# A change to a kernel

A Trainium2 kernel in raw Bass. Each change is traced through the code before it is run; then its result is given, and at the end why.

## The inputs

From the reference program:

~~~python
D_MODEL = 1024
BATCH = 1
SEQ = 256
DEPTH = 1
CHUNK = 64
Q_BLOCK = 128
EPS = 1e-6
FOX_HEADS = 4
FOX_DIM = 128
GDN_HEADS = 4
GDN_DK = 128
GDN_DV = 128
GDN_CONV = 4
SB_HEADS = 4
SB_DIM = 128
MEM_TOKENS = 256
MEM_HEADS = 4
MEM_DIM = 128
D_FF = 2816
FFN_CONV = 3
N_BRANCH = 3
FOX_W = FOX_HEADS * FOX_DIM
GDN_KW = GDN_HEADS * GDN_DK
GDN_VW = GDN_HEADS * GDN_DV
SB_W = SB_HEADS * SB_DIM
MEM_W = MEM_HEADS * MEM_DIM
IN_SPLITS = (
    FOX_W, FOX_W, FOX_W, FOX_HEADS,
    GDN_KW, GDN_KW, GDN_VW, GDN_HEADS, GDN_HEADS, GDN_VW,
    SB_W, SB_W, SB_W,
    N_BRANCH * D_MODEL,
)
N_IN = sum(IN_SPLITS)
RET_WIDTH = D_MODEL // 2
RET_HEADS = 4
RET_HEAD_DIM = RET_WIDTH // RET_HEADS
CONV_WIDTH = D_MODEL - RET_WIDTH
CONV_GROUPS = 8
CONV_K = 3
MIX_WIDTH = RET_WIDTH + CONV_WIDTH
IN_COLS = 4 * RET_WIDTH + 3 * CONV_WIDTH
CHUNK_2 = 128
ROPE_BASE = 10000.0
N_GROUPS = 8
EXPERTS_PER_GROUP = 8
N_EXPERTS = N_GROUPS * EXPERTS_PER_GROUP
TOP_K = 2
MOE_BLOCK = 128
def setup_inputs(seed=0):
    out = dict(first_inputs(seed))
    for name, value in second_inputs(seed + 1).items():
        if name != "x":
            out[name + "_2"] = value
    return out
def setup_inputs(seed=0):
    import zlib
    import numpy as np
    out = dict(_drawn_inputs(seed))
    spreads = {}
    factors = {'fox_qnorm': 5.192,
     'fox_knorm': 7.632,
     'gdn_onorm': 3.56,
     'gate_bias': 8.0,
     'norm_xq': 8.0,
     'norm_mem': 8.0,
     'mq_norm': 8.0,
     'mk_norm': 8.0,
     'ffn_conv_b': 4.565,
     'ret_gn_w_2': 5.577,
     'norm2_w_2': 3.207,
     'router_g_b_2': 8.0,
     'router_e_b_2': 8.0,
     'final_norm_w_2': 2.845}
    for name, (base, spread) in spreads.items():
        noise = np.random.default_rng([zlib.crc32(name.encode()), seed]).standard_normal(out[name].shape)
        drawn = base * np.exp(spread * noise) if base else spread * noise
        out[name] = __import__('jax').numpy.asarray(drawn.astype(out[name].dtype))
    for name, factor in factors.items():
        out[name] = (out[name] * factor).astype(out[name].dtype)
    return out
~~~

## The kernel

This version passes the check below. Parts that the changes do not touch are left out, as marked.

~~~python
from contextlib import ExitStack
import numpy as np
import concourse.bass as bass
from concourse import mybir
ALU = mybir.AluOpType
ACT = mybir.ActivationFunctionType
F32 = mybir.dt.float32
I32 = mybir.dt.int32
BF16 = mybir.dt.bfloat16
F32R = mybir.dt.float32r
AX = mybir.AxisListType.X
P = 128
T = 256
TT = T // P
D = 1024
DC = D // P
# ... lines 17 to 20 left out
E = 64
CAP = 32
GROUP = 4
NG = E // GROUP
MAXPASS = T // CAP
# ... lines 26 to 29 left out
SLOT = 4096
UNIT = 2048
RAW = 5
HIGH = 3
def columns(*parts):
    at, n = {}, 0
    for name, width in parts:
        at[name] = slice(n, n + width)
        n += width
    return at, n
C1, NC1 = columns(("ident", P), ("ones", 256), ("inv1024", P), ("eps", 1), ("before", P), ("slots", CAP),
                  ("outranks", E), ("steps", MAXPASS - 1),
                  ("inv128", P), ("tri", P), ("fox_mask", 384), ("sb_neg", 384), ("sb_mask", 384), ("chunk_mask", P),
                  ("levels", P * len(LEVELS)), ("sel", H * 256), ("negsel", H * P), ("reset", T))
C1_EARLY = C1["inv128"].start
C2, NC2 = columns(("rot", P), ("cosq", T), ("sinq", T), ("cosk", T), ("sink", T), ("decay", H * 384))
SM, NSM = columns(("norm_mix", DC), ("norm_xq", DC), ("norm_mem", DC), ("norm_ffn", DC), ("norm1", DC),
                  ("norm2", DC), ("final", DC), ("fox_q", 1), ("fox_k", 1), ("gdn_o", 1), ("mq", 1), ("mk", 1),
                  ("ret_gn", H), ("gate_b", 3 * DC), ("gdn_conv", 48), ("ffn_conv", 6 * FC), ("ffn_b", 2 * FC),
                  ("conv2", 12), ("rows", 3))
# ... lines 50 to 54 left out
for _j in range(FC // 2):
    UNITS += [f"U{_c}" for _c in (2 * _j + 2, 2 * _j + 3) if _c < FC] + [f"D{_j}"]
# ... lines 57 to 59 left out
ORDER = {name: n for n, name in enumerate(UNITS)}
def program(nc, c1_in, c2_in, sm_in, rb_in, x_in, mem_in, dense_in, rows_w_in, router_w_in, final_w_in, experts_in, out):
    with ExitStack() as ctx:
        sems = {}
        def sem(name):
            if name not in sems:
                sems[name] = ctx.enter_context(nc.semaphore(name))
            return sems[name]
        WORDS = 57128
        arena_at = -(-nc.sbuf_base // 32) * 32
# ... lines 70 to 76 stand in the diff
            assert at + int(np.prod(shape)) <= WORDS, (name, at, shape)
            t = nc.alloc_sbuf_tensor_at(name, [P, *shape], dtype, offset=arena_at + 4 * at)
            return t[(slice(None),) * (1 + len(shape))]
        def rounded(name, at, *shape):
            return placed(name, at, shape, F32R)
        def carve(stage, at, *parts):
            tensors = {}
            for name, *shape in parts:
                tensors[name] = placed(f"{stage}_{name}", at, shape)
                at += int(np.prod(shape))
            return tensors, at
        A, FREE = carve("a", 0, ("gdn_qk", H, 2, T), ("gdn_v", H, T), ("kd", 2 * H, 2, P), ("k_in", 2 * H, P),
                        ("k_tail", 2 * H, P), ("eg", H, T))
        RING = FREE
        raw = carve("w", RING, ("raw", RAW, UNIT))[0]["raw"]
        w_low = rounded("w_low", RING, RAW, UNIT)
# ... lines 93 to 101 stand in the diff
                      ("sb_q", H, T), ("sb_k", H, T), ("sb_v", TT, 512), ("gz", H, T), ("v_in", 2 * H, P),
                      ("state", H, P), ("s", 2, 384), ("pt", 2, 384), ("vnew", 512), ("rows", 6, T), ("tok", TT, 24), ("st", 32), ("rows_w", DC, ROWS_W))
        A.update(AB)
        A["tmp"] = carve("a", _ - DC * ROWS_W, ("tmp", 512))[0]["tmp"]
        A["h"] = carve("a", LATE, ("h", DC, T))[0]["h"]
# ... lines 107 to 112 left out
        CHUNK_ROWS = tuple(slice(c * CHUNK, (c + 1) * CHUNK) for c in range(2))
        A["gsb"] = half(sq[:, 4:8, :].rearrange("p a b -> p (a b)"), 512)
        A["tmp2"] = carve("a", LATE, ("tmp2", 4, 512))[0]["tmp2"]
        W4 = H * T
        ya = rounded("ya_high", LATE + 2 * W4, H, T), rounded("ya_low", LATE + 3 * W4, H, T)
        yc = rounded("yc_high", LATE + 5 * W4, H, T), rounded("yc_low", LATE + 6 * W4, H, T)
        yb = rounded("yb_high", LATE + 9 * W4, H, T), rounded("yb_low", LATE + 8 * W4, H, T)
        M_G = LATE + 4 * W4
        m_gained = rounded("m_gained_high", M_G, DC, T), rounded("m_gained_low", M_G + DC * T, DC, T)
        warm_zero = placed("warm_zero", M_G + 2 * DC * T, (P,), BF16)
        A["mixed"] = carve("a", 0, ("mixed", DC, T))[0]["mixed"]
        mixed = rounded("mixed_high", 3 * W4, DC, T), rounded("mixed_low", 5 * W4, DC, T)
        M, _ = carve("m", LATE, ("mem", DC, T), ("hm_hi", DC, T), ("hm_lo", DC, T), ("q", H, T), ("k", H, T), ("v", TT, 512),
                     ("s", 2, 512), ("pt", 2, 512), ("st", 32), ("sq", H, T), ("sq_q", H, T))
        mem_raw = placed("mem_raw", LATE + 2 * W4, (DC, T))
        mem_sq = placed("mem_sq", LATE + 5 * W4, (DC, T))
        hm = rounded("hm_high", LATE + 2 * W4, DC, T), rounded("hm_low", LATE + 4 * W4, DC, T)
        ym = rounded("ym_high", LATE + 6 * W4, H, T), rounded("ym_low", LATE + 7 * W4, H, T)
        F, _ = carve("f", LATE + DC * T, ("y", 3, 2, T), ("sa", 3, T), ("act", 2, T), ("act_hi", 4, T), ("act_lo", 4, T),
                     ("ym", 5, T), ("g_hi", DC, T), ("g_lo", DC, T), ("up", 2, 2, T))
        F_G = LATE + 8 * W4
        act_high, act_low = rounded("act_high", F_G - 13 * T, 4, T), rounded("act_low", F_G - 9 * T, 4, T)
        f_gained = rounded("f_gained_high", F_G, DC, T), rounded("f_gained_low", F_G + DC * T, DC, T)
        R, _ = carve("r", LATE, ("cat", DC, T), ("q", H, T), ("k", H, T), ("kraw", H, T), ("v", TT, 512), ("qraw", H, T),
                     ("g", H, T), ("gb", H, T), ("gc", H, T), ("pt", 2, 384))
        R_AT = {nm: LATE + DC * T + n * W4 for n, nm in enumerate(("q", "k", "kraw", "v", "qraw", "g", "gb", "gc", "pt"))}
        R["c2"] = carve("r", 0, ("c2", NC2))[0]["c2"]
        v_sums = carve("r", NC2, ("v_sums", 8))[0]["v_sums"]
        cat = rounded("cat_high", LATE + 2 * W4, DC, T), rounded("cat_low", LATE + 4 * W4, DC, T)
        R_G = LATE + DC * T + 6 * W4
        R_END = -(-_ // 8) * 8
        r_gained = rounded("r_gained_high", R_G, DC, T), rounded("r_gained_low", R_END, DC, T)
        X, X_END = carve("x", LATE, ("lg", TT, 72), ("one_g", TT, 8), ("el", TT, E), ("r", TT, 64),
                     ("gate", TT, E), ("member", TT, E), ("rank", TT, E), ("htok", TT, D), ("s", TT, GROUP * CAP),
                     ("sg", TT, GROUP * P), ("xt", DC, P), ("sil", P), ("act", P), ("actT", P), ("yb", T),
                     ("scat", T), ("count", 80))
        X["zero"] = placed("x_zero", X_END, (P,), BF16)
        X_END += P // 2
        X["router_w"] = carve("x", X_END + 3 * SLOT, ("router_w", DC, 72))[0]["router_w"]
        sq_last = half(X["htok"][:, 0, 0:2 * T])
        tok_w = carve("y", 0, ("w", D))[0]["w"]
        tok_sq = carve("y", H_AT + 2 * DC * T, ("sq", TT, 4, T))[0]["sq"]
        tok_out = carve("y", H_AT, ("out", TT, D))[0]["out"]
        tok_st = X["r"].rearrange("p a b -> p (a b)")
# ... lines 157 to 163 stand in the diff
        ident = C("ident")
        class Banks:
            def __init__(self, name, banks):
# ... lines 167 to 192 left out
                eng.sem_inc(sem(f"{self.name}_empty{self.units[unit] % len(self.banks)}"), 1)
            def emptied(self, ins, unit):
                ins.then_inc(sem(f"{self.name}_empty{self.units[unit] % len(self.banks)}"), 1)
        proj = Banks("proj", (0, 1, 2, 3))
        aux = Banks("aux", (4, 5, 6, 7))
        GU_BANK = (6, 4)
# ... lines 199 to 218 stand in the diff
        def loaded(name):
            n = place(name)
            return sem(f"unit_loaded{n}"), 16 * (1 + len([u for u in UNITS[:ORDER[name]] if place(u) == n]))
        WEIGHT_PIECES = {UNITS[0]: 4, UNITS[1]: 2}
# ... lines 223 to 243 left out
        block = ctx.enter_context(nc.Block())
        @block.tensor
        def _(pe):
# ... lines 247 to 254 left out
            def chunk_of(pair, *at):
                return [v[(slice(None), *at)] for v in pair]
# ... lines 257 to 326 left out
            def unit_in_pieces(name, steps):
                n, at = ORDER[name], DC // WEIGHT_PIECES[name]
                ps = half(proj.fill(pe, name))
                w = [v.rearrange("p (k n) -> p k n", k=DC) for v in (high(name), low(name))]
                for k in range(DC):
                    if k in steps:
                        steps[k]()
                    if k % at == 0:
                        pe.wait_ge(sem("w_low"), pieces(n) - WEIGHT_PIECES[name] + k // at + 1)
# ... lines 336 to 342 left out
            pe.wait_ge(sem("consts_loaded"), 16)
# ... lines 344 to 346 left out
            pe.wait_ge(sem("late_consts_loaded"), 48)
            ps = aux.fill(pe, "rows")
            for k in range(DC):
                last = mm(ps[0:ROWS_W, 0:T], A["rows_w"][:, k, :], A["h"][:, k, :], start=(k == 0), stop=(k == DC - 1))
            aux.filled(last, "rows")
# ... lines 352 to 358 left out
            pe.wait_ge(sem("late_consts_loaded"), 48)
            pe.wait_ge(sem("gdn_rows"), 1)
            for unit_name, rows_of in (("tok", ((0, 64), (1, 64))), ("tok_beta", ((2, 32),))):
                ps = aux.fill(pe, unit_name)
                for t in range(TT):
                    for j, (row, base) in enumerate(rows_of):
                        o = (len(rows_of) * t + j) * H
                        last = mm(ps[:, o:o + H], A["rows"][base:base + H, row, t * P:(t + 1) * P],
                                  ident[base:base + H, base:base + H], start=True, stop=True)
# ... lines 368 to 370 left out
            for t in range(TT):
                last = mm(ps[:, t * H:(t + 1) * H], A["rows"][0:H, 3, t * P:(t + 1) * P], ident[0:H, 0:H],
# ... lines 373 to 628 left out
            down_ps = [half(aux.fill(pe, f"down{b}")) for b in range(4)]
            def down(j):
                w = parts(f"D{j}", 2)
                ends = j == FC // 2 - 1
                steps = [(c, n) for c in range(2) for n in range(DC)]
                for c, n in sorted(steps, key=lambda step: step[1] // 2) if ends else steps:
# ... lines 635 to 639 left out
                    if ends and c == 1 and n % 2:
                        aux.filled(last, f"down{n // 2}")
                    elif not ends and n == DC - 1:
                        last.then_inc(sem("ffn_act_used"), 1)
                done[f"D{j}"] = aux.full("down3") if ends else (sem("ffn_act_used"), 2 * j + 2)
            up(2); up(3)
            up(4); down(0)
            up(5); down(1)
            for c in range(4, FC, 2):
# ... lines 649 to 651 left out
                down(c // 2)
# ... lines 653 to 770 left out
            ps = aux.fill(pe, "count")
            mm(ps[:, 0:E], C("ones", n=P), X["member"][:, 0, :], start=True, stop=False)
            aux.filled(mm(ps[:, 0:E], C("ones", n=P), X["member"][:, 1, :], start=False, stop=True), "count")
# ... lines 774 to 777 left out
                              X["s"][:, t, :], start=(t == 0), stop=(t == TT - 1))
                return last
# ... lines 780 to 798 stand in the diff
                                  expert_gu(j, k)[:, :, s * P:(s + 1) * P], start=(k == 0), stop=(k == DC - 1))
# ... lines 800 to 806 stand in the diff
                    gather_pair(1)
                    aux.wait_empty(pe, "rank")
                else:
                    for c in range(DC):
                        last = gather(c, 4 + c // 4, c % 4)
                        if c == 3:
                            last.then_inc(sem("xt_lo"), 1)
# ... lines 814 to 824 stand in the diff
                        last = nc.tensor.transpose(psum[:, 7, 256 + t * P:256 + (t + 1) * P],
                                                   X["sg"][:, t, j * P:(j + 1) * P], ident)
# ... lines 827 to 843 stand in the diff
                        for s in range(4):
# ... lines 845 to 854 stand in the diff
            last.then_inc(sem("moe_done"), 1)
        @block.scalar
        def _(act):
            chain = [0]
            ac = nc.scalar.activation
            def link(ins):
                chain[0] += 1
                ins.then_inc(sem("act_chain"), 1)
                act.wait_ge(sem("act_chain"), chain[0])
            warmed = [0]
            def warm(function):
                n = warmed[0]
                ac(warm_out[0:1, n:n + 1], c1[0:1, C1["eps"]], function)
# ... lines 868 to 878 left out
            def mean_root(name):
                act.wait_ge(*aux.full(f"ms_{name}"))
                ps = psum[:, aux.banks[aux.units[f"ms_{name}"] % len(aux.banks)], :]
                link(ac(sq[:, 0, :], ps[:, T:2 * T], ACT.Sqrt, scale=1.0 / (32 * D), bias=C("eps")))
# ... lines 883 to 908 left out
            act.dma_start(sm, sm_in).then_inc(sem("small_loaded"), 16)
# ... lines 910 to 913 left out
            def first_high(name, q):
                n = UNIT // WEIGHT_PIECES[name]
# ... lines 916 to 931 left out
            act.wait_ge(sem("consts_loaded"), 16)
# ... lines 933 to 938 left out
            for nm, first in (("gq", 0), ("gk", H), ("gv", 2 * H)):
                for u in range(2):
                    if nm == "gv":
                        ps = half(proj.wait(act, f"{nm}{u}"))
                    else:
                        ahead({"gq": "gv1", "gk": f"gz{u}"}[nm], 0)
                        act.wait_ge(sem("up_scaled"), first // 2 + u + 1)
                        ps = A[f"fox_{nm[1]}"][:, 2 * u:2 * u + 2, :]
                    for i in range(2):
                        ch = first + 2 * u + i
# ... lines 949 to 951 left out
            ps = aux.wait(act, "rows")
            rw = A["rows"]
            ac(rw[0:H, 4, :], ps[0:H, 0:T], ACT.Abs, bias=S_("rows", 0, 0, H))
            ac(rw[64:64 + H, 4, :], ps[64:64 + H, 0:T], ACT.Abs, bias=S_("rows", 2, 64, H))
            link(ac(rw[32:32 + H, 2, :], ps[32:32 + H, 0:T], ACT.Sigmoid))
            ac(rw[0:H, 4, :], rw[0:H, 4, :], ACT.Exp, scale=-1.0)
            ac(A["st"][64:64 + H, 30:31], S_("rows", 1, 64, H), ACT.Exp)
# ... lines 959 to 1036 left out
            def solve_evac(lv, c):
                ps = aux.wait(act, f"x{lv}{c}")
                rows = CHUNK_ROWS[c]
# ... lines 1040 to 1193 left out
            def tap(c):
                if c == 5 or c >= 6 and c % 2 == 0:
                    ahead(f"D{c // 2 - 2}")
# ... lines 1197 to 1217 left out
            ahead(f"D{FC // 2 - 2}")
# ... lines 1219 to 1221 left out
            ahead(f"D{FC // 2 - 1}")
# ... lines 1223 to 1301 left out
            ac(X["count"][:, 20:22], ps[:, 0:2], ACT.Sqrt, bias=C("eps")).then_inc(sem("n2_root"), 1)
            act.wait_ge(sem("n2_factor"), 1)
            def keep_htok(hf):
                for t in range(TT):
                    ps = proj.wait(act, f"htok{t}{hf}")
                    ac(X["htok"][:, t, hf * 512:(hf + 1) * 512], ps, ACT.Copy,
                       scale=X["count"][:, 22 + t:23 + t]).then_inc(sem("htok"), 1)
# ... lines 1309 to 1312 left out
            for t in range(TT):
                last = ac(X["r"][:, t, 8:16], X["lg"][:, t, 0:8], ACT.Exp, bias=X["r"][:, t, 1:2],
                          scale=X["count"][:, 22 + t:23 + t], accum_out=X["r"][:, t, 2:3])
            last.then_inc(sem("router_exp"), 1)
            act.wait_ge(sem("expert_max"), 1)
            for t in range(TT):
                last = ac(X["r"][:, t, 40:48], X["r"][:, t, 32:40], ACT.Exp, bias=X["r"][:, t, 4:5],
                          scale=X["count"][:, 22 + t:23 + t])
# ... lines 1321 to 1331 left out
            def group_pass(i, first=False):
                if not first:
                    act.wait_ge(sem("xt_lo"), i + 2)
                    ac(X["xt"][:, 0:4, :], half(psum[:, 4, :], P), ACT.Copy).then_inc(sem("xt_lo_kept"), 1)
                for j in range(GROUP):
                    q = i * GROUP + (j + 1)
                    act.wait_ge(sem("gate_up"), q + 3)
                    ac(X["sil"], psum[:, GU_BANK[j % 2], 0:P], ACT.Silu).then_inc(sem("e_silu"), 1)
                    act.wait_ge(sem("scatter"), q)
                    ac(X["scat"], psum[:, 7, 256:512], ACT.Copy).then_inc(sem("scatter_kept"), 1)
# ... lines 1342 to 1350 stand in the diff
            for t in range(TT):
                last = ac(tok_sq[:, t, :, :], psum[:, 0:4, t * T:(t + 1) * T], ACT.Square, accum_out=tok_st[:, t:t + 1])
            link(last)
            ac(tok_st[:, 2:4], tok_st[:, 0:2], ACT.Sqrt, scale=1.0 / D, bias=C("eps")).then_inc(sem("root_ready"), 1)
        @block.vector
        def _(dve):
            V = nc.vector
            chain = [0]
            def link(ins):
                chain[0] += 1
                ins.then_inc(sem("dve_chain"), 1)
                dve.wait_ge(sem("dve_chain"), chain[0])
# ... lines 1363 to 1414 left out
            def first_low(name, q):
                n = UNIT // WEIGHT_PIECES[name]
# ... lines 1417 to 1439 left out
            def conv(nm, u):
# ... lines 1441 to 1443 left out
                for s in (1, 2, 3):
                    for i in range(2):
                        ch = 2 * n + i
                        o = conv_dst(ch)[:, s:T]
                        ins = V.scalar_tensor_tensor(o, ps[:, i, 0:T - s], S_("gdn_conv", 4 * ch + 3 - s), o,
                                                     ALU.mult, ALU.add)
# ... lines 1450 to 1467 left out
            dve.wait_ge(sem("late_consts_loaded"), 48)
            ps = aux.wait(dve, "rows")
            dve.wait_ge(sem("rows_ln"), 1)
            rw = A["rows"]
            V.tensor_scalar(rw[0:H, 4, :], ps[0:H, 0:T], S_("rows", 0, 0, H), 0.0, ALU.add, ALU.min)
            link(V.tensor_scalar(rw[64:64 + H, 4, :], ps[64:64 + H, 0:T], S_("rows", 2, 64, H), 0.0, ALU.add, ALU.max))
            V.tensor_tensor(rw[0:H, 4, :], rw[0:H, 4, :], rw[0:H, 5, :], ALU.subtract)
            link(V.tensor_tensor(rw[64:64 + H, 4, :], rw[64:64 + H, 4, :], rw[64:64 + H, 5, :], ALU.add))
            aux.emptied(V.tensor_tensor_scan(rw[0:H, 3, :], C("ones", H), rw[0:H, 4, :], 0.0, ALU.mult, ALU.add), "rows")
            link(V.tensor_scalar(rw[64:64 + H, 4, :], rw[64:64 + H, 4, :], A["st"][64:64 + H, 30:31], -1.0, ALU.mult, ALU.mult))
            dve.sem_inc(sem("fox_c"), 1)
            link(V.tensor_tensor_scan(rw[64:64 + H, 0, :], C("reset", H, base=64), rw[64:64 + H, 4, :], 0.0, ALU.mult, ALU.add))
# ... lines 1480 to 1554 left out
            def solve_sub(lv, c, nm):
                ps = aux.wait(dve, f"{nm}{lv}{c}")
                rows = CHUNK_ROWS[c]
# ... lines 1558 to 1799 left out
            for b in range(4):
                ps = aux.wait(dve, f"down{b}")
# ... lines 1802 to 1865 left out
            def conv_taps(u):
                dve.wait_ge(sem("conv_tap"), u + 1)
                for s in (1, 2):
                    for i in range(2):
                        ch = 2 * u + i
                        o = R["cat"][:, H + ch, s:T]
                        last = V.scalar_tensor_tensor(o, R["gc"][:, ch, 0:T - s], S_("conv2", 3 * ch + 2 - s), o,
                                                      ALU.mult, ALU.add)
# ... lines 1874 to 1910 left out
            for i in range(2):
                ps = proj.wait(dve, f"o211_{i}")
                link(V.tensor_tensor(x[:, 6 + i, :], x[:, 6 + i, :], ps[:, 0:T], ALU.add))
# ... lines 1914 to 1920 left out
            V.reciprocal(X["count"][:, 22:24], X["count"][:, 20:22]).then_inc(sem("n2_factor"), 1)
            dve.wait_ge(sem("late_consts_loaded"), 48)
            for t in range(TT):
                ps = aux.wait(dve, f"router{t}")
                last = V.scalar_tensor_tensor(lg[:, t, :], rb, X["count"][:, 20 + t:21 + t], ps[:, 0:72], ALU.mult, ALU.add)
# ... lines 1926 to 1929 left out
            def ahead_of(out, values):
# ... lines 1931 to 1936 left out
                link(V.tensor_reduce(out, pairs, AX, ALU.add))
# ... lines 1938 to 1943 left out
            link(V.tensor_reduce(r[:, :, 32:40], X["el"].rearrange("p t (g e) -> p t e g", e=8), AX, ALU.add))
# ... lines 1945 to 1952 left out
            factor = X["count"][:, 22:24].rearrange("p (a b) -> p a b", b=1)
# ... lines 1954 to 1957 left out
            def ranked(g0, n):
                return V.scalar_tensor_tensor(X["rank"][:, :, g0:g0 + n], half(ps[:, 0:2 * E], E)[:, :, g0:g0 + n], 2.0 * T,
                                              X["member"][:, :, g0:g0 + n], ALU.add, ALU.mult)
            link(ranked(0, GROUP))
# ... lines 1962 to 1965 left out
            placed_at(X["rank"][:, :, 0:GROUP], GROUP).then_inc(sem("placed"), 1)
            link(ranked(GROUP, E - GROUP))
            aux.release(dve, "rank")
            def places(g0):
                for t in range(TT):
                    rk = X["rank"][:, t, bass.ds(g0, GROUP)]
                    last = V.tensor_tensor(half(X["s"][:, t, :], CAP),
                                           C("slots").rearrange("p (a b) -> p a b", a=1).broadcast_to([P, GROUP, CAP]),
                                           rk.rearrange("p (a b) -> p a b", b=1).broadcast_to([P, GROUP, CAP]),
                                           ALU.is_equal)
                last.then_inc(sem("placed"), 1)
            def gated(g0):
                for t in range(TT):
                    gt = X["gate"][:, t, bass.ds(g0, GROUP)]
                    s = X["s"][:, t, :].rearrange("p (a r c) -> p a r c", a=GROUP, r=1).broadcast_to([P, GROUP, 4, CAP])
                    last = V.tensor_tensor(X["sg"][:, t, :].rearrange("p (a r c) -> p a r c", a=GROUP, r=4), s,
                                           gt.rearrange("p (a r c) -> p a r c", r=1, c=1).broadcast_to([P, GROUP, 4, CAP]),
                                           ALU.mult)
                    rk = X["rank"][:, t, bass.ds(g0, GROUP)]
                    last = V.tensor_scalar(rk, rk, -float(CAP), None, ALU.add)
                last.then_inc(sem("places"), 1)
            ps = aux.wait(dve, "count")
            link(V.tensor_reduce(X["count"][:, 0:1], ps[:, 0:E], AX, ALU.max))
# ... lines 1989 to 1996 stand in the diff
            link(V.tensor_tensor(r[:, :, 7:8], r[:, :, 6:7], r[:, :, 2:3], ALU.mult))
            link(V.reciprocal(r[:, :, 7:8], r[:, :, 7:8]))
# ... lines 1999 to 2002 left out
            def group_pass(i, first=False):
                if not first:
                    dve.wait_ge(sem("xt_hi"), i + 2)
                    V.tensor_copy(X["xt"][:, 4:8, :], half(psum[:, 5, :], P)).then_inc(sem("xt_hi_kept"), 1)
                for j in range(GROUP):
# ... lines 2008 to 2014 stand in the diff
                places(g0)
# ... lines 2016 to 2024 stand in the diff
            inverse_root(tok_st[:, 2:4])
            for t in range(TT):
# ... lines 2027 to 2032 left out
        def _(sp):
            for hf in range(2):
                c = slice(hf * DC // 2, (hf + 1) * DC // 2)
                sp.dma_start(x[:, c, :], x_in[:, c, :]).then_inc(sem(f"x_loaded{hf}"), 16)
                c = slice(hf * UNIT // 2, (hf + 1) * UNIT // 2)
                sp.dma_start(raw[:, place(UNITS[0]), c], dense_in[0][:, c]).then_inc(
                    sem("first_half_loaded") if hf == 0 else loaded(UNITS[0])[0], 16)
# ... lines 2040 to 2063 stand in the diff
                    load_early(2, 2000, 4048)
                if n >= RAW:
                    sp.wait_ge(*done[UNITS[n - RAW]])
# ... lines 2067 to 2073 stand in the diff
                    sp.wait_ge(*added(0)(3))
# ... lines 2075 to 2083 stand in the diff
                    load_early(2, EARLY_GU[2] * 1024, 2 * SLOT)
                sp.dma_start(raw[:, place(name), :], dense_in[n]).then_inc(loaded(name)[0], 16)
                if name == "g21":
                    sp.wait_ge(sem("ret_p"), H)
                    load_early(0, 0, EARLY_GU[0] * 1024)
                if name == "o200":
                    sp.wait_ge(sem("ret_o"), H)
                    load_early(2, 4048, EARLY_GU[2] * 1024)
            def load_slot(u):
                raw_at, high_at = UNIT * place(u) - SLOT, UNIT * (ORDER[u] % HIGH)
                assert 0 <= raw_at <= 2 * SLOT - 2 * UNIT
                g = E_W["gu1"].rearrange("p c g f -> p (c g f)")
                load_part(1, raw_at, UNIT, g[:, raw_at:raw_at + UNIT], "gu_loaded1")
# ... lines 2097 to 2113 stand in the diff
            def load_last_slot(i):
                raw_at, n = UNIT * place("o211") - SLOT + i * UNIT // 2, UNIT // 2
                assert ORDER["o211"] % HIGH == 1
                load_part(1, raw_at, n, E_W["gu1"].rearrange("p c g f -> p (c g f)")[:, raw_at:raw_at + n], "gu_loaded1")
                load_part(1, 2 * SLOT + i * n, n, expert_dn[1][:, i, :], "dn_loaded1")
# ... lines 2119 to 2158 stand in the diff
                o = (slice(None), q // 2, slice(q % 2 * 512, (q % 2 + 1) * 512))
                sp.dma_start(out[o], tok_out[o]).then_inc(sem("stored"), 16)
            sp.wait_ge(sem("stored"), 64)
def constants():
    i = np.arange(P)
    c1 = np.zeros((P, NC1), np.float32)
    def put(c, at, name, v):
        c[:, at[name]] = v
    put(c1, C1, "ident", np.eye(P))
    put(c1, C1, "ones", 1.0)
    put(c1, C1, "inv128", 1.0 / P)
    put(c1, C1, "inv1024", 1.0 / D)
    put(c1, C1, "tri", i[:, None] >= i[None, :])
    put(c1, C1, "before", i[:, None] < i[None, :])
    causal = np.where(i[None, :] <= i[:, None], 0.0, NEG)
    put(c1, C1, "fox_mask", np.concatenate([causal, np.zeros((P, P)), causal], 1))
# ... lines 2175 to 2177 left out
    put(c1, C1, "sb_neg", np.where(ok, -1.0, 0.0))
    put(c1, C1, "sb_mask", np.where(ok, 0.0, NEG))
    same = i[:, None] // CHUNK == i[None, :] // CHUNK
    put(c1, C1, "chunk_mask", np.where(same & (i[None, :] >= i[:, None]), 0.0, NEG))
# ... lines 2182 to 2184 left out
    put(c1, C1, "levels", np.concatenate(lv, 1))
    for hd in range(H):
        c1[i % 32 == hd, C1["sel"].start + hd * 256:C1["sel"].start + (hd + 1) * 256] = 1.0
        c1[i % 32 == hd, C1["negsel"].start + hd * P:C1["negsel"].start + (hd + 1) * P] = -1.0
    put(c1, C1, "slots", 2 * T + np.arange(CAP)[None, :])
    n = np.arange(E)
    put(c1, C1, "outranks", np.where(n % 8 < n // 8, 0.0, np.finfo(np.float32).tiny)[None, :])
    put(c1, C1, "reset", (np.arange(T) % CHUNK != 0)[None, :])
    put(c1, C1, "steps", CAP * np.arange(1, MAXPASS)[None, :])
    put(c1, C1, "eps", EPS)
    c2 = np.zeros((P, NC2), np.float32)
    hf = P // 2
# ... lines 2197 to 2214 left out
    return c1, c2
def kernel(**inputs):
# ... lines 2217 to 2222 left out
    def tile(w):
        return w.reshape(-1, P, w.shape[1]).transpose(1, 0, 2)
    c1, c2 = constants()
    sm = np.zeros((P, NSM), f32)
    def put(name, v):
        sm[:, SM[name]] = v
# ... lines 2229 to 2233 left out
    for name, key in (("gdn_conv", "gdn_conv"), ("ffn_conv", "ffn_conv"), ("conv2", "conv_w_2")):
        w = a[key][0]
        put(name, w.reshape(w.shape[0], -1, P).transpose(2, 1, 0).reshape(P, -1))
    r0 = SM["rows"].start
    sm[0:H, r0] = a["fox_fbias"][0]
    sm[64:64 + H, r0 + 1] = a["gdn_a_log"][0]
    sm[64:64 + H, r0 + 2] = a["gdn_dt_bias"][0]
# ... lines 2241 to 2247 left out
    for j, name in enumerate(("ff", "gb", "ga")):
        rows_w[:, :, 32 * j:32 * j + H] = tile(col[name])
    win2, wo2 = a["w_in_2"][0], a["w_o_2"][0]
    dense = np.empty((len(UNITS), P, UNIT), f32)
    def lay(name, w):
        dense[ORDER[name]] = tile(w).reshape(P, UNIT)
        if name == "o211":
            dense[ORDER[name]] = tile(w).reshape(P, DC, 2, P).transpose(0, 2, 1, 3).reshape(P, UNIT)
    def lay_all(name, w, width):
        for u in range(w.shape[1] // width):
# ... lines 2258 to 2260 left out
    for bn, b in enumerate("abc"):
        for hf in range(2):
            lay_all(f"g{b}{hf}", col["gate"][:, bn * D + hf * 512:bn * D + (hf + 1) * 512], 256)
        lay_all(f"o{b}_", a[f"w_o{b}"][0], 512)
    for hf in range(2):
# ... lines 2266 to 2271 left out
    up, dn = a["w_up"][0], a["w_down"][0]
    for c in range(FC):
        lay(f"U{c}", np.concatenate([up[:, c * P:(c + 1) * P], up[:, (FC + c) * P:(FC + c + 1) * P]], 1))
    for j in range(FC // 2):
        lay(f"D{j}", dn[j * 256:(j + 1) * 256])
    for j, name in enumerate(("q2", "k2", "v2", "g2", "gb2", "gc2", "u2")):
        lay_all(name, win2[:, j * 512:(j + 1) * 512], 256)
    router_w = np.ascontiguousarray(tile(np.concatenate(
        [a["router_g_w_2"][0], a["router_e_w_2"][0].transpose(1, 0, 2).reshape(D, E)], 1)))
    rb = np.ascontiguousarray(np.broadcast_to(
        np.concatenate([a["router_g_b_2"][0], a["router_e_b_2"][0].reshape(-1)])[None, :], (P, 72)))
    final_w = np.ascontiguousarray(np.broadcast_to(a["final_norm_w_2"].reshape(1, D), (P, D)).astype(f32))
    experts = np.empty((E, P, 3 * SLOT), f32)
    ev = experts.reshape(E, P, 3, SLOT)
    gub = np.stack([a["w_gate_2"][0], a["w_up_2"][0]], 2).reshape(E, DC, P, 1024).transpose(0, 2, 1, 3)
    ev[:, :, 0] = gub[:, :, 0:4].reshape(E, P, SLOT)
    ev[:, :, 1] = gub[:, :, 4:8].reshape(E, P, SLOT)
    ev[:, :, 2] = a["w_down_2"][0].reshape(E, 4, P, D).transpose(0, 2, 1, 3).reshape(E, P, SLOT)
# ... lines 2290 to 2294 left out
    for name, v in (("c1", c1), ("c2", c2), ("small", sm), ("router_b", rb), ("x_t", features(a["x"])),
# ... lines 2296 to 2298 left out
        args.append(nc.dram_tensor(name, v.shape, mybir.dt.from_np(v.dtype), kind="ExternalInput").ap())
    args.append(nc.dram_tensor("out_t", (P, TT, D), F32, kind="ExternalOutput").ap())
# ... lines 2301 to 2303 left out
    return np.ascontiguousarray(got.transpose(1, 0, 2).reshape(T, D))[None]
~~~

## The check

Each version is built for the chip and then run in the instruction-level simulator with its race detector on. The run must end, and the outputs must be finite and agree with the reference within bounds. A version can fail by a data race, a semaphore race, a deadlock, NaN or inf, wrong values, a read of memory that it has not written, or a refusal by the build. The simulator fills memory that was never written with NaN and refuses most reads of bytes that still belong to an earlier tile. The race detector takes semaphore waits and drains, with what follows from them, as order. Queue order serves between TensorE's matmuls and transposes, except in the row-tile case below; on another engine it does not order a compute instruction's write after an earlier compute instruction's read, whatever the distance. It also counts as data races, when nothing orders them, two engines on one PSUM bank and 32-partition quadrant, reads included; two matmuls from different row tiles of one tiling mode into one bank and quadrant; and two Pool instructions in which different Q7 cores both read or both write the same 16 partitions, the cores being counted from each operand's start partition. A wait on an engine's compute instruction covers its earlier compute instructions. Most reads of SBUF or PSUM bytes last written under another tensor's name are refused, padding included.

## Change 1, to the kernel above

~~~diff
--- before.py
+++ after.py
@@ -70,7 +70,7 @@
         arena = ctx.enter_context(nc.sbuf_tensor("arena", [P, WORDS], F32))
         psum = ctx.enter_context(nc.psum_tensor("psum", [P, 8, 512], F32))
         warm_out = ctx.enter_context(nc.sbuf_tensor("warm_out", [P, 16], F32))
-        n_iter_i = ctx.enter_context(nc.sbuf_tensor("n_iter_i", [P, 1], I32))
+        last_pass_i = ctx.enter_context(nc.sbuf_tensor("last_pass_i", [P, 1], I32))
         def half(v, w=T):
             return v.rearrange("p (a b) -> p a b", b=w)
         def placed(name, at, shape, dtype=F32):
@@ -93,9 +93,10 @@
         w_high = rounded("w_high", RING + RAW * UNIT, HIGH, UNIT)
         RINGS_END = RING + (RAW + HIGH) * UNIT
         assert RINGS_END == 6 * SLOT, RINGS_END
-        B, LATE = carve("all", RINGS_END, ("c1", NC1), ("sm", NSM), ("rb", 72), ("x", DC, T), ("h", DC, T), ("h_lo", DC, T),
+        B, LATE = carve("all", RINGS_END, ("c1", C1_EARLY), ("sm", NSM), ("rb", 72), ("c1_late", NC1 - C1_EARLY),
+                        ("x", DC, T), ("h", DC, T), ("h_lo", DC, T),
                         ("sq", DC, T))
-        c1, sm, rb, x, h, sq = (B[k] for k in ("c1", "sm", "rb", "x", "h", "sq"))
+        c1, c1_late, sm, rb, x, h, sq = (B[k] for k in ("c1", "c1_late", "sm", "rb", "x", "h", "sq"))
         H_AT = LATE - 3 * DC * T
         h_high, h_low = rounded("h_high", H_AT, DC, T), rounded("h_low", H_AT + DC * T, DC, T)
         AB, _ = carve("a", LATE, ("t", 2 * H, P), ("u", 2 * H, P), ("fox_q", H, T), ("fox_k", H, T), ("fox_v", TT, 512),
@@ -157,7 +158,8 @@
         def C(name, rows=P, lo=0, n=None, base=0):
             s = C1[name]
             n = s.stop - s.start if n is None else n
-            return c1[base:base + rows, s.start + lo:s.start + lo + n]
+            at = s.start + lo
+            return c1[base:base + rows, at:at + n] if at < C1_EARLY else c1_late[base:base + rows, at - C1_EARLY:at - C1_EARLY + n]
         def S_(name, i=0, base=0, rows=P):
             c = SM[name].start + i
             return sm[base:base + rows, c:c + 1]
@@ -199,20 +201,23 @@
         E_W, E_END = carve("e", 0, *((f"{nm}{b}", *shape) for b in range(2)
                                  for nm, shape in (("gu", (DC, 2, 512)), ("dn", (4, D)))))
         assert E_END == RINGS_END
-        E_W["gu2"] = carve("e", X_END, ("gu2", DC, 2, 512))[0]["gu2"]
-        E_W["dn2"] = carve("e", H_AT + DC * T, ("dn2", 4, D))[0]["dn2"]
-        E_W["gu3_lo"] = carve("e", RINGS_END + C1_EARLY, ("gu3_lo", DC // 2, 2, 512))[0]["gu3_lo"]
-        E_W["gu3_hi"] = carve("e", H_AT - DC * T, ("gu3_hi", DC // 2, 2, 512))[0]["gu3_hi"]
-        E_W["dn3"] = carve("e", X_END + 2 * SLOT, ("dn3", 4, D))[0]["dn3"]
+        EXPERT = 3 * SLOT
+        EXPERT_AT = (0, EXPERT, X_END, LATE - EXPERT)
+        for j in (2, 3):
+            E_W.update(carve("e", EXPERT_AT[j], (f"gu{j}", DC, 2, 512), (f"dn{j}", 4, D))[0])
+        for j in range(GROUP):
+            E_W[f"all{j}"] = carve("e", EXPERT_AT[j], (f"all{j}", EXPERT))[0][f"all{j}"]
         expert_dn = [E_W[f"dn{j}"] for j in range(GROUP)]
+        GU_PIECES = (2, 5, 4, 1)
+        DN_PIECES = (2, 3, 2, 1)
+        SECOND_PIECES = (5, 2, 2, 3)
+        LOADED_BY = [GU_PIECES[j] + SECOND_PIECES[j] - 1 for j in range(GROUP)]
         EARLY_GU = {0: 3, 2: 5}
         assert NC2 <= EARLY_GU[0] * 1024
         assert X_END + 2000 >= R_AT["gb"] and X_END + 4048 >= R_AT["pt"]
         assert R_END <= X_END + EARLY_GU[2] * 1024 + 304
         def expert_gu(j, k):
-            if j < 3:
-                return E_W[f"gu{j}"][:, k, :, :]
-            return E_W["gu3_lo"][:, k, :, :] if k < DC // 2 else E_W["gu3_hi"][:, k - DC // 2, :, :]
+            return E_W[f"gu{j}"][:, k, :, :]
         LAST = len(UNITS) - 1
         def place(name):
             return (ORDER[name] - LAST - 1) % RAW
@@ -780,19 +785,18 @@
             def gather_pair(q):
                 gather(2 * q, 4 + q % 2, 0)
                 gather(2 * q + 1, 4 + q % 2, 1).then_inc(sem("xt_lo" if q < 2 else "xt_hi"), 1)
-            def gate_up(i, j, first=False):
-                loads = {0: 2 if first else 5, 1: 5, 2: 4, 3: 1}[j]
-                pe.wait_ge(sem(f"gu_loaded{j}"), (i + loads) * 16)
+            def gate_up(i, j, first=False, is_last=False):
+                pe.wait_ge(sem(f"gu_loaded{j}"), 16 * GU_PIECES[j] if first else (i + LOADED_BY[j]) * 16)
                 for k in range(DC):
-                    if first and k % 2 == 0:
+                    if first and j == 0 and k % 2 == 0:
                         if k:
                             gather_pair(k // 2 + 1) if k < DC - 2 else None
                         pe.wait_ge(sem("xt_lo_kept" if k < DC // 2 else "xt_hi_kept"), k // 2 % 2 + 1)
                     elif j == 0 and k == DC // 2:
                         pe.wait_ge(sem("xt_hi_kept"), i + 2)
-                    if j == 3 and k == DC // 2:
+                    if j == 3 and k == DC // 2 and (first or is_last):
                         add_zeros(24)
-                        pe.wait_ge(sem("gu_loaded3_hi"), (i + 2) * 16)
+                        pe.wait_ge(sem("gu_loaded3_hi"), 32 if first else 48)
                     for s in range(4):
                         last = mm(half(psum[32 * s:32 * s + 32, GU_BANK[j % 2], 0:256], P),
                                   X["xt"][:, k, CAP * j:CAP * (j + 1)],
@@ -800,7 +804,7 @@
                     if first and j == 0 and k in (1, 3, 5):
                         last.then_inc(sem("gate_up"), 1)
                 last.then_inc(sem("gate_up"), 1)
-            def group_pass(i, first=False):
+            def group_pass(i, first=False, is_last=False):
                 pe.wait_ge(sem("placed"), i + 1)
                 if first:
                     gather_pair(0)
@@ -814,11 +818,11 @@
                     last.then_inc(sem("xt_hi"), 1)
                     pe.wait_ge(sem("xt_lo_kept"), i + 2)
                 gate_up(i, 0, first)
-                gate_up(i, 1)
+                gate_up(i, 1, first)
                 for j in range(GROUP):
                     q = i * GROUP + (j + 1)
                     if j >= 2:
-                        gate_up(i, j)
+                        gate_up(i, j, first, is_last)
                     if j == 0:
                         pe.wait_ge(sem("places"), i + 1)
                     for t in range(TT):
@@ -827,17 +831,23 @@
                     last.then_inc(sem("scatter"), 1)
                     pe.wait_ge(sem("e_act"), q)
                     nc.tensor.transpose(psum[:, GU_BANK[j % 2], 256:384], X["act"], ident).then_inc(sem("e_turned"), 1)
-                    if j == 3:
+                    in_halves = j == 3 and (first or is_last)
+                    if in_halves:
                         add_zeros(16)
                     pe.wait_ge(sem("e_actT"), q)
                     pe.wait_ge(sem("scatter_kept"), q)
-                    pe.wait_ge(sem(f"dn_loaded{j}"), (i + {0: 2, 1: 3, 2: 2, 3: 1}[j]) * 16)
+                    if first:
+                        pe.wait_ge(sem(f"dn_loaded{j}"), 16 * DN_PIECES[j])
+                    elif in_halves:
+                        pe.wait_ge(sem("dn_loaded3"), 32)
                     for c in range(4):
-                        if j == 3 and c == 2:
-                            pe.wait_ge(sem("dn_loaded3_hi"), (i + 1) * 16)
+                        if in_halves and c == 2:
+                            pe.wait_ge(sem("dn_loaded3_hi"), 16 if first else 32)
                         for s in range(4):
                             last = mm(psum[32 * s:32 * s + 32, 7, 0:256], X["actT"][:, CAP * c:CAP * (c + 1)],
                                       expert_dn[j][:, c, s * T:(s + 1) * T], start=(c == 0), stop=(c == 3))
+                        if first and j == 0 and c < 3:
+                            last.then_inc(sem("down"), 1)
                     last.then_inc(sem("down"), 1)
                     pe.wait_ge(sem("e_y"), q)
                     for t in range(TT):
@@ -845,10 +855,11 @@
                             last = mm(psum[:, s, t * T:(t + 1) * T], X["scat"][32 * s:32 * s + 32, t * P:(t + 1) * P],
                                       X["yb"][32 * s:32 * s + 32, :], start=False, stop=False, skip_group_check=True)
             group_pass(0, True)
-            pe.wait_ge(sem("n_iter"), 1)
-            n_iter = pe.value_load(n_iter_i[0:1, 0:1], min_val=NG, max_val=NG * MAXPASS)
-            with pe.Fori(1, n_iter) as i:
+            pe.wait_ge(sem("last_pass"), 1)
+            last_pass = pe.value_load(last_pass_i[0:1, 0:1], min_val=NG - 1, max_val=NG * MAXPASS - 1)
+            with pe.Fori(1, last_pass) as i:
                 group_pass(i)
+            group_pass(last_pass, is_last=True)
             for b in range(4):
                 last = mm(psum[:, b, 0:2], X["zero"][:, 0:P], X["zero"][:, 0:2], start=False, stop=True,
                           skip_group_check=True)
@@ -1342,9 +1353,9 @@
                     act.wait_ge(sem("e_turned"), q)
                     ac(X["actT"], psum[:, GU_BANK[j % 2], 256:384], ACT.Copy).then_inc(sem("e_actT"), 1)
             group_pass(0, True)
-            act.wait_ge(sem("n_iter"), 1)
-            n_iter = act.value_load(n_iter_i[0:1, 0:1], min_val=NG, max_val=NG * MAXPASS)
-            with act.Fori(1, n_iter) as i:
+            act.wait_ge(sem("last_pass"), 1)
+            last_pass = act.value_load(last_pass_i[0:1, 0:1], min_val=NG - 1, max_val=NG * MAXPASS - 1)
+            with act.Fori(1, last_pass + 1) as i:
                 group_pass(i)
             warm(ACT.Sqrt)
             act.wait_ge(sem("moe_done"), 1)
@@ -1989,8 +2000,8 @@
             link(V.tensor_scalar(X["count"][:, 8:8 + MAXPASS - 1], C("steps"), X["count"][:, 0:1], float(NG),
                                  ALU.is_lt, ALU.mult))
             link(V.tensor_reduce(X["count"][:, 1:2], X["count"][:, 8:8 + MAXPASS - 1], AX, ALU.add))
-            link(V.tensor_scalar(X["count"][:, 1:2], X["count"][:, 1:2], float(NG), None, ALU.add))
-            V.tensor_copy(n_iter_i[:, :], X["count"][:, 1:2]).then_inc(sem("n_iter"), 1)
+            link(V.tensor_scalar(X["count"][:, 1:2], X["count"][:, 1:2], float(NG - 1), None, ALU.add))
+            V.tensor_copy(last_pass_i[:, :], X["count"][:, 1:2]).then_inc(sem("last_pass"), 1)
             dve.wait_ge(sem("router_exp"), 2)
             link(V.tensor_tensor(r[:, :, 40:48], r[:, :, 40:48], r[:, :, 56:64], ALU.mult))
             link(V.tensor_reduce(r[:, :, 6:7], r[:, :, 40:48], AX, ALU.add))
@@ -2008,7 +2019,7 @@
                     q = i * GROUP + (j + 1)
                     dve.wait_ge(sem("e_silu"), q)
                     V.tensor_tensor(X["act"], X["sil"], psum[:, GU_BANK[j % 2], P:2 * P], ALU.mult).then_inc(sem("e_act"), 1)
-                    dve.wait_ge(sem("down"), q)
+                    dve.wait_ge(sem("down"), q + 3)
                     V.tensor_copy(X["yb"], psum[:, 7, 0:256]).then_inc(sem("e_y"), 1)
                 g0 = ((i + 1) % NG) * GROUP
                 dve.wait_ge(sem("places"), i + 1)
@@ -2016,9 +2027,9 @@
                 dve.wait_ge(sem("placed"), i + 2)
                 gated(g0)
             group_pass(0, True)
-            dve.wait_ge(sem("n_iter"), 1)
-            n_iter = dve.value_load(n_iter_i[0:1, 0:1], min_val=NG, max_val=NG * MAXPASS)
-            with dve.Fori(1, n_iter) as i:
+            dve.wait_ge(sem("last_pass"), 1)
+            last_pass = dve.value_load(last_pass_i[0:1, 0:1], min_val=NG - 1, max_val=NG * MAXPASS - 1)
+            with dve.Fori(1, last_pass + 1) as i:
                 group_pass(i)
             dve.wait_ge(sem("moe_done"), 1)
             dve.wait_ge(sem("final_w_loaded"), 16)
@@ -2040,24 +2051,15 @@
             def load_part(e, at, n, dst, landed):
                 sp.dma_start(dst, experts_in[bass.ds(e, 1), :, at:at + n].rearrange("a p w -> p (a w)")
                              ).then_inc(sem(landed), 16)
-            def load_gate_up(e, j):
-                load_part(e, 0, 2 * SLOT, E_W[f"gu{j}"].rearrange("p c g f -> p (c g f)"), f"gu_loaded{j}")
             def load_early(j, at, to):
                 load_part(j, at, to - at, E_W[f"gu{j}"].rearrange("p c g f -> p (c g f)")[:, at:to], f"gu_loaded{j}")
-            def load_gate_up3(e, nm):
-                load_part(e, SLOT * (nm == "gu3_hi"), SLOT, E_W[nm].rearrange("p c g f -> p (c g f)"),
-                          "gu_loaded3" if nm == "gu3_lo" else "gu_loaded3_hi")
-            def load_down(e, j):
-                if j < 3:
-                    load_part(e, 2 * SLOT, SLOT, expert_dn[j].rearrange("p c d -> p (c d)"), f"dn_loaded{j}")
-                    return
-                for hf, landed in enumerate(("dn_loaded3", "dn_loaded3_hi")):
-                    load_part(e, 2 * SLOT + hf * UNIT, UNIT,
-                              expert_dn[j][:, 2 * hf:2 * hf + 2, :].rearrange("p c d -> p (c d)"), landed)
+            def load_down_half(e, hf, landed):
+                load_part(e, 2 * SLOT + hf * UNIT, UNIT,
+                          expert_dn[e][:, 2 * hf:2 * hf + 2, :].rearrange("p c d -> p (c d)"), landed)
             for n, name in enumerate(UNITS):
                 if n == RAW:
                     sp.dma_start(A["rows_w"], rows_w_in).then_inc(sem("late_consts_loaded"), 16)
-                    sp.dma_start(c1[:, C1_EARLY:], c1_in[:, C1_EARLY:]).then_inc(sem("late_consts_loaded"), 16)
+                    sp.dma_start(c1_late, c1_in[:, C1_EARLY:]).then_inc(sem("late_consts_loaded"), 16)
                     sp.dma_start(rb, rb_in).then_inc(sem("late_consts_loaded"), 16)
                 if name == "o211":
                     sp.wait_ge(sem("cat"), H)
@@ -2067,7 +2069,7 @@
                 if n == 0:
                     continue
                 if n == 2:
-                    sp.dma_start(c1[:, 0:C1_EARLY], c1_in[:, 0:C1_EARLY]).then_inc(sem("consts_loaded"), 16)
+                    sp.dma_start(c1, c1_in[:, 0:C1_EARLY]).then_inc(sem("consts_loaded"), 16)
                 if n == ORDER["oa_1"] + RAW:
                     sp.dma_start(mem_raw, mem_in).then_inc(sem("mem_loaded"), 16)
                 if name == "U4":
@@ -2075,9 +2077,9 @@
                     sp.dma_start(R["c2"], c2_in).then_inc(sem("c2_loaded"), 16)
                     sp.dma_start(X["router_w"], router_w_in).then_inc(sem("c2_loaded"), 16)
                 if name == "U12":
-                    load_down(3, 3)
+                    load_part(2, 2 * SLOT, SLOT, expert_dn[2].rearrange("p c d -> p (c d)"), "dn_loaded2")
                 if name == "U16":
-                    load_gate_up3(3, "gu3_lo")
+                    load_early(3, 0, SLOT)
                 if name == "U20":
                     load_early(0, EARLY_GU[0] * 1024, 2 * SLOT)
                 if n == ORDER["k21"] + RAW:
@@ -2097,17 +2099,14 @@
                 if high_at == 0:
                     load_part(1, 3 * UNIT, UNIT, g[:, 3 * UNIT:], "gu_loaded1")
                 else:
-                    load_down_half(1, high_at // UNIT - 1)
-            def load_down_half(e, hf):
-                load_part(e, 2 * SLOT + hf * UNIT, UNIT, expert_dn[e][:, 2 * hf:2 * hf + 2, :].rearrange("p c d -> p (c d)"),
-                          f"dn_loaded{e}")
+                    load_down_half(1, high_at // UNIT - 1, "dn_loaded1")
             sp.wait_ge(*done["g21"])
-            load_down_half(2, 0)
-            load_down_half(0, 0)
+            load_down_half(3, 0, "dn_loaded3")
+            load_down_half(0, 0, "dn_loaded0")
             sp.wait_ge(sem("cat"), 2 * H)
             load_early(2, 0, 2000)
             sp.wait_ge(*done["o200"])
-            load_down_half(0, 1)
+            load_down_half(0, 1, "dn_loaded0")
             for u in ("o201", "o210"):
                 sp.wait_ge(*done[u])
                 load_slot(u)
@@ -2119,40 +2118,47 @@
             sp.wait_ge(*proj.full("o211_0"))
             load_last_slot(0)
             sp.wait_ge(sem("sq_read"), 1)
-            load_down_half(2, 1)
+            load_down_half(3, 1, "dn_loaded3_hi")
             sp.wait_ge(*done["o211"])
             load_last_slot(1)
-            g = E_W["gu3_hi"].rearrange("p c g f -> p (c g f)")
+            g = E_W["gu3"].rearrange("p c g f -> p (c g f)")
             sp.wait_ge(*proj.full(f"htok{TT - 1}1"))
-            load_part(3, SLOT + UNIT, UNIT, g[:, UNIT:], "gu_loaded3_hi")
+            load_part(3, SLOT + UNIT, UNIT, g[:, SLOT + UNIT:], "gu_loaded3_hi")
             sp.wait_ge(sem("x_kept"), 4)
-            load_part(3, SLOT, UNIT, g[:, 0:UNIT], "gu_loaded3_hi")
-            def load_next(e, i, j):
-                sp.wait_ge(sem("gate_up"), i * GROUP + j)
-                if j < 3:
-                    load_gate_up(e, j)
-                else:
-                    load_gate_up3(e, "gu3_lo")
-                    load_gate_up3(e, "gu3_hi")
-                sp.wait_ge(sem("down"), i * GROUP + (j - 3))
-                load_down(e, j)
-            g = E_W["gu0"].rearrange("p c g f -> p (c g f)")
+            load_part(3, SLOT, UNIT, g[:, SLOT:SLOT + UNIT], "gu_loaded3_hi")
+            def load_second(j, at, to):
+                load_part(GROUP + j, at, to - at, E_W[f"all{j}"][:, at:to], f"gu_loaded{j}")
             for q in range(4):
                 sp.wait_ge(sem("gate_up"), q + 1)
-                load_part(GROUP, q * UNIT, UNIT, g[:, q * UNIT:(q + 1) * UNIT], "gu_loaded0")
+                load_second(0, q * UNIT, (q + 1) * UNIT)
             sp.wait_ge(sem("gate_up"), GROUP + 1)
-            load_gate_up(GROUP + 1, 1)
+            load_second(1, 0, 2 * SLOT)
             for j in range(2):
-                sp.wait_ge(sem("down"), j + 1)
-                load_down(GROUP + j, j)
+                sp.wait_ge(sem("down"), j + 4)
+                load_second(j, 2 * SLOT, EXPERT)
             for j in range(2, GROUP):
-                load_next(GROUP + j, 1, j)
-            sp.wait_ge(sem("n_iter"), 1)
-            n_iter = sp.value_load(n_iter_i[0:1, 0:1], min_val=NG, max_val=NG * MAXPASS)
-            with sp.Fori(2, n_iter) as i:
+                sp.wait_ge(sem("gate_up"), GROUP + j)
+                if j == 3:
+                    load_second(3, 0, SLOT)
+                load_second(j, SLOT if j == 3 else 0, 2 * SLOT)
+                sp.wait_ge(sem("down"), j + 4)
+                load_second(j, 2 * SLOT, EXPERT)
+            def load_expert(i, j):
+                sp.wait_ge(sem("down"), i * GROUP + j)
+                load_part(sp.snap((i % NG) * GROUP + j), 0, EXPERT, E_W[f"all{j}"], f"gu_loaded{j}")
+            sp.wait_ge(sem("last_pass"), 1)
+            last_pass = sp.value_load(last_pass_i[0:1, 0:1], min_val=NG - 1, max_val=NG * MAXPASS - 1)
+            with sp.Fori(2, last_pass) as i:
                 for j in range(GROUP):
-                    load_next(sp.snap((i % NG) * GROUP + j), i, j)
-            sp.wait_ge(sem("gate_up"), n_iter * GROUP + 3)
+                    load_expert(i, j)
+            for j in range(GROUP - 1):
+                load_expert(last_pass, j)
+            sp.wait_ge(sem("down"), last_pass * GROUP + 3)
+            e = sp.snap((last_pass % NG) * GROUP + 3)
+            for at, n, landed in ((0, SLOT, "gu_loaded3"), (SLOT, SLOT, "gu_loaded3_hi"), (2 * SLOT, UNIT, "dn_loaded3"),
+                                  (2 * SLOT + UNIT, UNIT, "dn_loaded3_hi")):
+                load_part(e, at, n, E_W["all3"][:, at:at + n], landed)
+            sp.wait_ge(sem("gate_up"), last_pass * GROUP + (GROUP + 3))
             sp.dma_start(tok_w, final_w_in).then_inc(sem("final_w_loaded"), 16)
             for q in range(4):
                 sp.wait_ge(sem("result"), q + 1)
~~~

### Trace

1. Hunks in order.
 - `n_iter_i` becomes `last_pass_i`, [P,1] int32, same size.
 - `B` is carved as `c1` (C1_EARLY), `sm`, `rb`, `c1_late`, then x, h, h_lo, sq. The total is unchanged.
 - `C()` picks `c1` or `c1_late`.
 - Each expert becomes one 12288-word span: at 0, 12288, X_END and LATE-12288. Names `gu{j}`, `dn{j}` and `all{j}` overlap there. New tuples `GU_PIECES`, `DN_PIECES`, `SECOND_PIECES`, `LOADED_BY`.
 - PE `gate_up`: new waits on `gu_loaded{j}` and `gu_loaded3_hi`.
 - PE `group_pass`: new waits on `dn_loaded{j}` in the first pass; three extra `down` increments; the last pass is peeled.
 - ACT and DVE: loop bounds and the `down` wait, now q+3.
 - DVE: `count` column computes last_pass, seeded with NG-1.
 - SP: `load_gate_up`, `load_gate_up3`, `load_down` and `load_next` go; `load_down_half` with a named semaphore, `load_second`, `load_expert` and a split last load come in; U12 and U16 loads are retargeted.

2. Layout of `c1_late`. Without levels, its width is 128+128+384*3+128+1024+512+256 = 3328. Six levels give 4096. Expert 3 starts at LATE-12288, which is 4096 words before `x`. Could it overwrite `rb`, read later by the router? The old `gu3_lo` took 4096 words from C1_EARLY at U16. A late part shorter by 128 would have hit `sm` words 0..127, including `norm2` and `ret_gn` used after U16. So the late part has at least 4096 words, and `rb`, now below it, is untouched. `gu3` covers the late constants, x and h; `dn3` covers h_lo and sq. The upper half of `gu3` and `dn3` are on the bytes that the old `gu3_hi` and `dn2` tensors used, so the retargeted half loads keep the old `g21` and `sq_read` gates. Closed.

3. Writers of `c1_late`: `sp.dma_start(c1_late, c1_in[:, C1_EARLY:])` with `late_consts_loaded`. `ident`, `ones`, `eps` and `steps` stand before `inv128`, so they stay in `c1`. Matching shapes; closed.

4. First-pass gate/up counts.
 - gu0: `load_early(0, 3072, 8192)` and `load_early(0, 0, 3072)`: 2 pieces, wait 32. Agrees.
 - gu1: `load_slot("o201")` and `load_slot("o210")` give one raw piece each. ORDER["o211"] % 3 is 1, so o210 has high_at 0 and adds the 3*UNIT piece. `load_last_slot(0)` and `(1)` add two. Total 5, wait 80. Agrees.
 - gu2: (2000,4048), (5120,8192), (4048,5120), (0,2000): 4, wait 64. Agrees.
 - gu3: `load_early(3, 0, SLOT)`: 1, wait 16. `gu_loaded3_hi`: two UNIT loads, wait 32. Agrees.

5. First-pass down counts against `DN_PIECES = (2, 3, 2, 1)`.
 - dn0: `load_down_half(0, 0, "dn_loaded0")` and `(0, 1, ...)`: 2, wait 32. Agrees.
 - dn1: o201 has high_at 4096, so one half; two from `load_last_slot`: 3, wait 48. Agrees.
 - dn3: `load_down_half(3, 0, "dn_loaded3")`: 16, wait 16; `dn_loaded3_hi` from `load_down_half(3, 1, ...)`: 16, wait 16. Agrees.
 - dn2: `load_part(2, 2 * SLOT, SLOT, ..., "dn_loaded2")` at U12: one load, hence 16. PE waits `16 * DN_PIECES[2]` = 32. Disagrees.

6. Can anything else raise `dn_loaded2`? Before the change the two increments were `load_down_half(2, 0)` and `load_down_half(2, 1)`, and pass 0 waited (0+2)*16 = 32. Pass 1 waited 48, matched by the single `load_down` in `load_next`. So two printed loads accounted exactly for the old count, with no hidden contributor needed. Both calls now name expert 3. `U12` occurs once in `UNITS`, and the new load is one DMA with `.then_inc(sem(landed), 16)`; the Trainium skill's DMA page says the full completion increment of such a DMA is 16. `load_second(2, 2 * SLOT, EXPERT)` raises `gu_loaded2`, not `dn_loaded2`. `load_expert` also raises `gu_loaded{j}`. No printed line supplies the second 16.

7. Pass 0 by hand. `gate_up` increments: j=0 gives 1,2,3,4; j=1 gives 5. For j=0 the down matmuls increment `down` at c=0,1,2,3, reaching 4; DVE waits q+3 = 4. For j=1 `down` becomes 5, DVE waits 5. SP: gate_up 1..4 releases the four expert-4 pieces, 5 releases `load_second(1, 0, 2 * SLOT)`, down 4 and 5 release the two down parts. These orders are sound.
 For j=2: `gate_up` reaches 6, `gu_loaded2` had 64. ACT does Silu, DVE makes `act`, PE transposes, ACT copies `actT` and keeps the scatter. PE then meets `pe.wait_ge(sem("dn_loaded2"), 32)` with the value 16.
 SP meanwhile passes gate_up>=6, issues the second gu2 load, and stops at `sp.wait_ge(sem("down"), 6)`. `down` is 5. DVE waits down>=6. ACT goes on to wait gate_up>=7, which PE would give after this point. All four are stopped.

8. Remaining places. Second set: pieces by `gu_loaded`: expert 0 four plus one = 5, expert 1 two, expert 2 two, expert 3 three; `SECOND_PIECES` = (5, 2, 2, 3). `LOADED_BY` = (6, 6, 5, 3), so pass 1 waits 7, 7, 6, 4 times 16, the exact totals. Pass 2 adds one each. `load_expert` waits down >= 4i+j; the previous pass's expert j brings `down` to 4(i-1)+j+1+3 = 4i+j. Agrees. In the last pass expert 3 adds one to `gu_loaded3`, `gu_loaded3_hi` reaches 48, `dn_loaded3` 32, `dn_loaded3_hi` 32. Agrees. PE runs 1..last_pass-1 plus the peeled pass; ACT and DVE run to last_pass inclusive. Agrees.

9. Names. `load_second` writes through `e_all{j}`, while `expert_gu` and `expert_dn` read `e_gu{j}` and `e_dn{j}`. The check refuses most reads of bytes last written under another tensor's name. Pass 0 reads come from loads made through `gu`/`dn` names, so those are consistent; the first cross-name read is in pass 1 at `gate_up(1, 0)`. That is a second fault, but PE must leave pass 0 to meet it.

10. Weighing. The stop at `dn_loaded2` >= 32 with 16 delivered occurs on every schedule, in pass 0 at expert 2. The cross-name reads in pass 1 lie behind it. The forecast is a hang.

Verdict before the run: it deadlocks (chance of passing: 3 in 100).

### Result

The version deadlocked.

~~~text
DeadlockException: Deadlock detected!
simulate(): machine quiescent with 52 timeline(s) still parked — deadlock:
  core 0 I-10597: parked on SemWait { wait: SyncWait { sync_type: semaphore, id: 182, ant_name: Some("down"), wait_mode: sem_ge_imm, wait_value: Some(6), wait_reg: None }, receive_overhead_ns: 7 }
  core 0 I-10964: parked on SemWait { wait: SyncWait { sync_type: semaphore, id: 182, ant_name: Some("down"), wait_mode: sem_ge_imm, wait_value: Some(6), wait_reg: None }, receive_overhead_ns: 0 }
  core 0 I-11112: parked on SemWait { wait: SyncWait { sync_type: semaphore, id: 96, ant_name: Some("barrier_Pool_Activation_PE_DVE_SP_gather"), wait_mode: sem_ge_imm, wait_value: Some(4), wait_reg: None }, receive_overhead_ns: 8 }
[cut]
~~~

## Trying a fix

Step 7: the vector engine and SP park on `down` >= 6 because PE waits for `dn_loaded2` >= 32 and gets 16. `DN_PIECES[2]` must be 1, as the load is whole. Step 9's cross-name reads come next, so `gu` and `dn` must become views of `all`.

~~~diff
--- before.py
+++ after.py
@@ -204,11 +204,11 @@
         EXPERT = 3 * SLOT
         EXPERT_AT = (0, EXPERT, X_END, LATE - EXPERT)
-        for j in (2, 3):
-            E_W.update(carve("e", EXPERT_AT[j], (f"gu{j}", DC, 2, 512), (f"dn{j}", 4, D))[0])
         for j in range(GROUP):
             E_W[f"all{j}"] = carve("e", EXPERT_AT[j], (f"all{j}", EXPERT))[0][f"all{j}"]
+            E_W[f"gu{j}"] = E_W[f"all{j}"][:, 0:2 * SLOT].rearrange("p (c g f) -> p c g f", c=DC, g=2)
+            E_W[f"dn{j}"] = E_W[f"all{j}"][:, 2 * SLOT:EXPERT].rearrange("p (c d) -> p c d", c=4)
         expert_dn = [E_W[f"dn{j}"] for j in range(GROUP)]
         GU_PIECES = (2, 5, 4, 1)
-        DN_PIECES = (2, 3, 2, 1)
+        DN_PIECES = (2, 3, 1, 1)
         SECOND_PIECES = (5, 2, 2, 3)
         LOADED_BY = [GU_PIECES[j] + SECOND_PIECES[j] - 1 for j in range(GROUP)]
~~~

PE now waits for the 16 that the `U12` load delivers, so expert 2 proceeds. Every expert load and matmul names the same `all{j}` tensor, at unchanged addresses and shapes, which removes the cross-name reads of pass 1. The views take no new space. The remaining risk is in the passes that the run had not reached: the peeled last pass, or a left-out line that uses one of the renamed tensors. The printed counts agree there, so a pass is likely. Chance of passing: 88 in 100.

The patched version passed the check.

The run confirms that the patched version ends with correct values and that the counts of the later passes hold; it was not run on a chip. The patch cures the hang and gives up nothing of the change. Both edits ran together, so the need for the views rests on the stated rule and on the code. The first `carve` still makes `gu` and `dn` tensors for experts 0 and 1, which the views replace.

## Why change 1 failed

A wait above the sum of all the increments that can precede it never passes, on any schedule; this comes from the code. Before the change two half loads of expert 2 matched the two increments that PE wanted. A chip would hang too: the Trainium skill's DMA page gives the full completion as 16, and nothing supplies more.

The second rule is the check's: most reads of SBUF or PSUM bytes last written under another tensor's name are refused. Formerly each load and read went through the same `gu` or `dn` tensor. The views leave the addresses as they were, so that part of the patch changes only the names that the check compares.

The trace in hindsight. Step 5 decided it, step 6 removed the doubt about hidden increments, and step 7 gave the value at which `down` stops.

Step 2 leaned on `LEVELS`, which is left out: 3328 plus six times 128 is 4096, inferred from the old layout working. Step 9's cross-name reads in pass 1 were never reached, so no run showed that fault alone; the patched version does not have it, since `gu{j}` and `dn{j}` are views of `all{j}`. Recounted, step 8's 7, 7, 6 and 4 agree, and the patched version ran through those passes.

To carry over. When loads are retargeted or merged between buffers, recount for each semaphore the DMAs that increment it and compare with every wait constant, including tables such as `DN_PIECES`, expert by expert. Where a merged load writes through a new tensor name, make the readers views of that tensor.
